# A change to a kernel

A Trainium2 kernel in Tile. Each change is traced through the code before it is run; then its result is given, and at the end why.

## The inputs

From the reference program:

~~~python
D_MODEL = 1024
BATCH = 1
SEQ = 1024
DEPTH = 1
GRID_W = 64
D_MIX = D_MODEL
D_CONV = D_MIX // 2
D_ATTN = D_MIX - D_CONV
HEAD_DIM = 64
N_HEADS = D_ATTN // HEAD_DIM
CONV_WIDTH = 31
NA_ROWS = 8
NA_COLS = 16
D_FF = -(-8 * D_MODEL // (3 * 256)) * 256
D_IN = 2 * D_CONV + 3 * D_ATTN
EPS = 1e-6
kernel_name = "hybrid_conformer_conv_neighbourhood_attn_block"
_drawn_inputs = setup_inputs
def setup_inputs(seed: int = 0) -> dict:
    key = jax.random.key(seed)
    ks = jax.random.split(key, 16)
    f32 = jnp.float32
    n = lambda k, shape, s: (jax.random.normal(k, shape, f32) * s).astype(f32)
    return {
        "x": n(ks[0], (BATCH, SEQ, D_MODEL), 1.0),
        "norm1_g": 1.0 + n(ks[1], (DEPTH, D_MODEL), 0.02),
        "w_in": n(ks[2], (DEPTH, D_MODEL, D_IN), D_MODEL ** -0.5),
        "q_norm_g": 1.0 + n(ks[3], (DEPTH, HEAD_DIM), 0.02),
        "k_norm_g": 1.0 + n(ks[4], (DEPTH, HEAD_DIM), 0.02),
        "rpb": n(ks[5], (DEPTH, N_HEADS, 2 * NA_ROWS - 1, 2 * NA_COLS - 1), 0.1),
        "dw_kernel": n(ks[6], (DEPTH, CONV_WIDTH, D_CONV), CONV_WIDTH ** -0.5),
        "dw_bias": n(ks[7], (DEPTH, D_CONV), 0.02),
        "conv_ln_g": 1.0 + n(ks[8], (DEPTH, D_CONV), 0.02),
        "conv_ln_b": n(ks[9], (DEPTH, D_CONV), 0.02),
        "w_out": n(ks[10], (DEPTH, D_MIX, D_MODEL), D_MIX ** -0.5),
        "norm2_g": 1.0 + n(ks[11], (DEPTH, D_MODEL), 0.02),
        "w_gate": n(ks[12], (DEPTH, D_MODEL, D_FF), D_MODEL ** -0.5),
        "w_up": n(ks[13], (DEPTH, D_MODEL, D_FF), D_MODEL ** -0.5),
        "w_down": n(ks[14], (DEPTH, D_FF, D_MODEL), D_FF ** -0.5),
    }
def setup_inputs(seed=0):
    import zlib
    import numpy as np
    out = dict(_drawn_inputs(seed))
    spreads = {}
    factors = {'norm1_g': 5.151,
     'q_norm_g': 8.0,
     'k_norm_g': 8.0,
     'rpb': 5.783,
     'dw_bias': 11.391,
     'conv_ln_g': 19.796,
     'conv_ln_b': 19.197,
     'norm2_g': 4.093}
    for name, (base, spread) in spreads.items():
        noise = np.random.default_rng([zlib.crc32(name.encode()), seed]).standard_normal(out[name].shape)
        drawn = base * np.exp(spread * noise) if base else spread * noise
        out[name] = __import__('jax').numpy.asarray(drawn.astype(out[name].dtype))
    for name, factor in factors.items():
        out[name] = (out[name] * factor).astype(out[name].dtype)
    return out
~~~

## The kernel

This version passes the check below. Parts that the changes do not touch are left out, as marked.

~~~python
import numpy as np
import concourse.bass as bass
import concourse.tile as tile
from concourse import bacc, bass_utils, mybir
F32 = mybir.dt.float32
F32R = mybir.dt.float32r
AF = mybir.ActivationFunctionType
OP = mybir.AluOpType
PSUM = bass.MemoryType.PSUM
P = 128
D = 1024
S = 1024
KB = D // P
DC = 512
NH = 8
HD = 64
CW = 31
FF = 2816
FB = FF // P
EPS = 1e-6
NEG = -1e30
GW = 64
AR = (11, 12)
SIDE = (16, 17, 18, 19, 20, 21, 22)
WIN = ((0, 23), (8, 31), (24, 31), (40, 24))
NCOL = (23, 31, 24)
# ... lines 27 to 58 left out
def body(tc, a):
    from contextlib import ExitStack
    with ExitStack() as ctx:
        build(ctx, tc, a)
def build(ctx, tc, a):
# ... lines 64 to 66 left out
    sb = ctx.enter_context(tc.tile_pool(name="sb", bufs=1))
    ps = ctx.enter_context(tc.tile_pool(name="ps", bufs=1, space=PSUM))
    ctx.enter_context(tc.manual_schedule())
    dr = ctx.enter_context(tc.tile_pool(name="dr", bufs=1, space=bass.MemoryType.DRAM))
    wide = ExitStack()
    psc = wide.enter_context(tc.tile_pool(name="psc", bufs=1, space=PSUM))
    late_ps = []
    def T(tag, shape, bufs, name, dt=F32):
        return sb.tile(shape, dt, tag=tag, bufs=bufs, name=name)
    def G(name, dt=F32):
        return T("G", [P, 1024], 21, name, dt)
    def R(name):
        return T("R", [P, 1024], 4, name)
    def H(name, dt=F32):
        return T("H", [P, 4096], 7, name, dt)
    def ST(name, dt=F32):
        return T("st", [P, 512], 5, name, dt)
    def SM(name, n=8):
        return T("sm", [P, 8], 12, name)[:, :n]
    def mm(name):
        return ps.tile([P, 512], F32, tag="mm", bufs=4, name=name)
    def tp(name):
        return ps.tile([P, 512], F32, tag="tp", bufs=2, name=name)
    def cv(name):
        return psc.tile([P, 1024], F32, tag="cv", bufs=1, name=name)
    def cx(name):
        return late_ps[0].tile([P, 512], F32, tag="cx", bufs=2, name=name)
    def split(hi, lo, src, sub=(pool,), cast=True):
        if cast:
            act.copy(hi, src)
        n = src.shape[-1] // len(sub)
        for i, eng in enumerate(sub):
            sl = slice(i * n, (i + 1) * n)
            eng.tensor_tensor(*[w[..., sl] for w in (lo, src, hi.bitcast(F32))], OP.subtract)
    def mac(acc, l, r, start, stop):
        (lh, ll), (rh, rl) = l, r
        pe.matmul(acc, lh, rh, start=start, stop=False, skip_group_check=True)
        pe.matmul(acc, lh, rl, start=False, stop=False, skip_group_check=True)
        pe.matmul(acc, ll, rh, start=False, stop=stop, skip_group_check=True)
    def lr(w):
        return w[:, :512], w[:, 512:]
    woven = []
    def weave():
        if woven:
            woven.pop(0)()
    def unravel():
        while woven:
            weave()
    chunks, raws = [], {}
    pos = [0, 0]
    def want(src, name, dst, sub=(pool,)):
        chunks.append((src, name, dst, sub))
    def issue(queue=None):
        if pos[0] < len(chunks):
            src, name, _, _ = chunks[pos[0]]
            if pos[0] not in raws:
                raws[pos[0]] = R(name + "r")
            d = raws[pos[0]]
            if len(src.shape) == 3:
                d = d.rearrange("p (k m) -> p k m", k=src.shape[1])
            sl = slice(512 if name == "wk0" else 0, None)
            (queue or nc.sync).dma_start(d[:, sl], src[:, sl])
            pos[0] += 1
    def take(n=1, ahead=True):
        for _ in range(n):
            i = pos[1]
            while pos[0] <= i:
                issue()
            _, _, dst, sub = chunks[i]
            hi, lo = dst()
            split(hi, lo, raws.pop(i), sub)
            pos[1] += 1
            if ahead and pos[0] < i + 4:
                issue()
# ... lines 141 to 146 left out
        def part(o):
            sl = slice(o, o + w)
            if sub is pool:
                dve.tensor_copy(hi[:, sl], raws[i][:, sl])
            split(hi[:, sl], lo[:, sl], raws[i][:, sl], (sub,), sub is not pool and i + o > 0)
            if o + w == 1024:
                raws.pop(i)
                issue()
        pos[1] += 1
        jobs.extend(lambda o=o: part(o) for o in range(0, 1024, w))
    def g_pair(name, into):
        def dst():
            hl = (G(name + "h", F32R), G(name + "l", F32R))
            into.append(hl)
            return hl
        return dst
    def quad(name, into):
        held, n = [], [0]
        def dst():
            if not held:
                held.append(H(name, F32R))
            o = n[0] * 2048
            n[0] += 1
            hl = (held[0][:, o:o + 1024], held[0][:, o + 1024:o + 2048])
            into.append(hl)
            return hl
        return dst
# ... lines 174 to 186 left out
        def dst():
            if (d, k0 // 4) == (1, 1):
                if not woq:
                    woq.append(H(f"wo{d}{k0}", F32R))
                o = k0 % 4 * 1024
                hl = (woq[0][:, o:o + 1024], woq[0][:, o + 1024:o + 2048])
            else:
                hl = (G(f"wo{d}{k0}h", F32R), G(f"wo{d}{k0}l", F32R))
            for j in range(2):
                wo[d, k0 + j] = [w[:, j * 512:(j + 1) * 512] for w in hl]
            return hl
        return dst
    WO_SUB = {(0, 2): (pool,) * 4, (1, 0): (pool, dve), (1, 2): (pool,) * 4, (1, 4): (pool, dve), (1, 6): (dve, pool)}
# ... lines 200 to 205 left out
    FIRST, SECOND, ALL = slice(0, 256), slice(256, 512), slice(0, 512)
    def load_x(t):
        x_t[t] = G(f"x{t}")
        nc.sync.dma_start(x_t[t], a["x"][t * P:(t + 1) * P, :])
    def load_xt(h, kp, sl):
        if (h, kp) not in xr:
            xr[h, kp] = G(f"xt{h}{kp}").rearrange("p (k s) -> p k s", s=512)
        ks = slice(1, 2) if (h, kp, sl) == (0, 0, FIRST) else slice(0, 2)
        nc.sync.dma_start(xr[h, kp][:, ks, sl], a["xt"][h, kp][:, ks, sl])
# ... lines 215 to 244 left out
    t1 = [dr.tile([NH, 16, 15, ncol], F32, name=f"t1{ty}") for ty, ncol in enumerate(NCOL)]
    tf = {(rh, ty): dr.tile([16, 8, NH, AR[rh] * NCOL[ty]], F32, name=f"tf{rh}{ty}")
          for rh in range(2) for ty in range(3)}
    def rstd_of(ss, scale, name):
        n = ss.shape[-1]
        sd = SM(name + "d", n)
        act.activation(sd, ss, AF.Sqrt, bias=eps, scale=scale)
        r = SM(name + "r", n)
        dve.reciprocal(r, sd)
        return r
    r1 = T("r1", [P, 8], 1, "r1")
    def h_split(h, k, sl):
        src, g = xr[h, k // 2][:, k % 2, sl], g1[:, k:k + 1]
        if h == 0:
            g = xa[:, 256 + k:257 + k]
            if (k, sl) == (0, FIRST):
                src = xa[:, :256]
        hi, lo = [w[:, k, sl] for w in hT[h]]
        act.activation(hi, src, AF.Copy, scale=g)
        dve.scalar_tensor_tensor(lo, src, g, hi.bitcast(F32), OP.mult, OP.subtract)
    def bn_sum(t, ss=None):
        st, mv = T("bn", [P, 2, 6], 2, f"sb{t}"), SM(f"sv{t}", 2)
        ss = SM(f"s1{t}", 1) if ss is None else ss
        for i in range(2):
            dve.bn_stats(st[:, i], x_t[t][:, i * 512:(i + 1) * 512])
        dve.bn_aggr(mv, st)
        dve.scalar_tensor_tensor(ss, mv[:, 0:1], mv[:, 0:1], mv[:, 1:2], OP.mult, OP.add)
        return ss, 1.0
    def sq_sum(t, ss=None):
        ss = SM(f"s1{t}", 1) if ss is None else ss
        act.activation(cv(f"j{t}"), x_t[t], AF.Square, accum_out=ss)
        return ss, 1.0 / D
    def stats1(t):
        root1(t, *(bn_sum if t % 2 else sq_sum)(t))
    def root1(t, ss, scale):
        n = ss.shape[-1]
        sd = SM(f"sd1{t}", n)
        act.activation(sd, ss, AF.Sqrt, bias=eps, scale=scale)
        dve.reciprocal(r1[:, t:t + n], sd)
    rb = []
    def r_rows(h):
        if not rb:
            rb.append(G("rb"))
        pt = tp(f"rb{h}")
        for i in range(4):
            pe.transpose(pt[:, i * P:(i + 1) * P], r1[:, 4 * h + i:4 * h + i + 1].to_broadcast([P, P]), ident)
        dve.tensor_copy(rb[0][:, h * 512:(h + 1) * 512], pt)
    def nat(n, t, bank=mm):
        z = bank(f"z{n}{t}")
        h, o = divmod(t * P, 512)
        for k in range(KB):
            mac(z, [q[:, k, o:o + P] for q in hT[h]],
                [q[:, (k % 2) * 512:(k % 2) * 512 + 512] for q in wn[n][k // 2]], k == 0, k == KB - 1)
            weave()
        return z
    u = []
    def span(t):
        lo, hi = max(0, 15 - t), min(S, S + 15 - t)
        return slice(lo, hi), slice(lo + t - 15, hi + t - 15)
    cs, cr = [], []
    def channel_sum(c):
        if c == 1:
            cs.append(G("cs"))
        if c > 0:
            pool.tensor_tensor(cs[0], u[0][0] if c == 1 else cs[0], u[c][0], OP.add)
    def sum_split(h):
        if h == 0:
            cr.extend([G("crh", F32R), G("crl", F32R), ST("onesr", F32R)[:, :P]])
            dve.tensor_scalar(cr[2], ident, 0.0, 1.0, op0=OP.mult, op1=OP.add)
        split(*[w[:, h * 512:(h + 1) * 512] for w in cr[:2] + cs])
# ... lines 315 to 353 left out
    def side():
        next(sides, None)
    conv = conv_taps()
    def pump(n):
        for _ in range(n):
            if not next(conv, False):
                return
# ... lines 361 to 374 left out
    def head_scale(n, t, z, sd):
        r = SM(f"r{n}{t}")
        dve.reciprocal(r, sd)
        zn = ST(f"zn{n}{t}")
        dve.scalar_tensor_tensor(zn.rearrange("p (h d) -> p h d", d=HD), z.rearrange("p (h d) -> p h d", d=HD),
                                 r1[:, t:t + 1], r[:, :, None].to_broadcast([P, NH, HD]), OP.mult, OP.mult)
        return zn
    def head_T(n, t, zn):
        pt = tp(f"zt{n}{t}")
        for c in range(4):
            pe.transpose(pt[:, c * P:(c + 1) * P], zn[:, c * P:(c + 1) * P], ident)
        if n == 0:
            q5 = qT.rearrange("p c (h b j i) -> p c h b j i", h=2, b=4, j=16)
            p5 = pt.rearrange("p (c i b j) -> p c i b j", c=4, i=2, j=16)
            for i in range(2):
                act.activation(q5[:, :, t // 4, :, :, 2 * (t % 4) + i], p5[:, :, i], AF.Copy, scale=qgs)
        else:
            act.activation(kT[:, :, t * P:(t + 1) * P], pt.rearrange("p (c s) -> p c s", s=P), AF.Copy, scale=kg)
    vd = dr.tile([S, 512], F32, name="vd")
    def value_out(t, z):
        vs = ST(f"vs{t}")
        act.activation(vs, z, AF.Copy, scale=r1[:, t:t + 1])
        nc.scalar.dma_start(vd[t * P:(t + 1) * P, :], vs)
    pend = []
    def step(post=None, n_taps=4):
        todo = pend[:]
        pend.clear()
        if post is not None:
            pend.append(post)
        behind()
        for f in todo:
            f(n_taps)
        if not todo:
            pump(n_taps)
        side()
    def head_post(n, t, z, lag=7):
        def f(n_taps):
            sd = head_sq(n, t, z)
            pump(2 + {(1, 5): 3, (0, 1): 2}.get((n, t), 0))
            zn = head_scale(n, t, z, sd)
            pump(1)
            woven.extend([lambda: None] * lag)
            woven.append(lambda: head_T(n, t, zn))
        return f
# ... lines 419 to 426 left out
        def gate(n_taps):
            sg = accs["sg"] = ST(f"sg{c}{h}")
            row = rb[0][:, h * 512:(h + 1) * 512]
            dve.tensor_tensor(sg, acc, row, OP.mult)
            act.activation(sg, sg, AF.Sigmoid)
            pump(2 if (c, h) == (1, 0) else 1)
            dve.tensor_tensor(sg, sg, row, OP.mult)
            pump(n_taps - 2)
        def val(n_taps):
            if h == 0:
                u.append([G(f"u{c}"), False])
            dve.tensor_tensor(u[c][0][:, h * 512:(h + 1) * 512], acc, accs["sg"], OP.mult)
            u[c][1] = h == 1
            pump(3)
        step((gate, val)[part])
    aside_dma = []
    zd = dr.tile([4, 2, 512], F32, name="zd")
# ... lines 444 to 449 left out
        def fill1(ty):
            n = 15 * NCOL[ty]
            nc.sync.dma_start(t1[ty].rearrange("h j u b -> (h j) (u b)"), neg[:, :n])
        def fill2(rh, ty):
            n = (3 if ty != 1 else 2) * AR[rh] * NCOL[ty]
            for o in range(0, NH * AR[rh] * NCOL[ty], n):
                w = min(n, NH * AR[rh] * NCOL[ty] - o)
                nc.sync.dma_start(tf[rh, ty].rearrange("j i h c -> (j i) (h c)")[:, o:o + w], neg[:, :w])
        def run(ty, j):
            b0, shift = ((max(j - 8, 0), 15), (j, 7), (min(j, 8), 7))[ty]
            o = b0 - j + shift
            nc.sync.dma_start(t1[ty][:, j, :, b0:b0 + 16], a["rpb"][:, :, o:o + 16])
        def rows_of(rh, ty, i):
            ncol = NCOL[ty]
            a0 = max(i - 4, 0) if rh == 0 else min(i, 4)
            u0 = a0 - i + (7 if rh == 0 else 3)
            nc.sync.dma_start(tf[rh, ty][:, i, :, a0 * ncol:(a0 + 8) * ncol],
                              t1[ty][:, :, u0:u0 + 8, :].rearrange("h j u b -> j h (u b)"))
# ... lines 468 to 476 left out
    def behind(n=6):
        for _ in range(n):
            if aside_dma:
                aside_dma.pop(0)()
    def project(n, t, post):
        z = nat(n, t)
        step(post(n, t, z))
    zs = [mm(f"z1{t}") for t in range(4)]
    def four(kp, js, ts):
        for j, t in ((j, t) for j in js for t in ts):
            k = 2 * kp + j
            mac(zs[t], [q[:, k, t * P:(t + 1) * P] for q in hT[0]],
                [q[:, j * 512:(j + 1) * 512] for q in wn[1][kp]], k == 0, k == KB - 1)
    def first_two(j):
        for part in range(2):
            for t in range(2):
                hi, lo = [q[:, j, t * P:(t + 1) * P] for q in hT[0]]
                wh, wl = [q[:, j * 512:(j + 1) * 512] for q in wn[1][0]]
                if part == 0:
                    pe.matmul(zs[t], hi, wh, start=j == 0, stop=False, skip_group_check=True)
                    pe.matmul(zs[t], lo, wh, start=False, stop=False, skip_group_check=True)
                else:
                    pe.matmul(zs[t], hi, wl, start=False, stop=False, skip_group_check=True)
# ... lines 500 to 519 left out
    ss = SM("s123", 2)
    stats1(0)
    sq_sum(2, ss[:, 0:1])
    stats1(1)
    root1(2, ss, sq_sum(3, ss[:, 1:2])[1])
    for t in range(4):
        four(3, (0, 1), (t,))
        if t < 3:
            head_post(1, t, zs[t], 2)(4)
    for q in range(4):
        load_xt(1, q, ALL)
    for t in range(4, 8):
        load_x(t)
    take(1)
    r_rows(0)
    head_post(1, 3, zs[3], 2)(4)
    for at_, k in zip((3, 4, 6, 7), range(4)):
        woven[at_] = lambda k=k: h_split(1, k, ALL)
    accs = {}
    glu_step(0, 0, 0, accs)
    for k in range(4, KB):
        h_split(1, k, ALL)
    ss = SM("s14", 4)
    for t in range(4, 8):
        bn_sum(t, ss[:, t - 4:t - 3])
    act.activation(ss, ss, AF.Sqrt, bias=eps)
    dve.reciprocal(r1[:, 4:], ss)
    glu_step(0, 0, 1, accs)
    accs = {}
    glu_step(0, 1, 0, accs)
    glu_step(0, 1, 1, accs, lambda _: r_rows(1))
    for t in range(4, 8):
        project(1, t, head_post)
        if t in (4, 6):
            take()
        if t == 4:
            bias_tables()
    for c in range(1, 4):
        for h in range(2):
            accs = {}
            for part in range(2):
                glu_step(c, h, part, accs)
                if c < 3 and part == 0 or c == 3 and (h, part) != (1, 1):
                    take(2 if c == 3 and h == part == 0 else 1)
    for t in range(8):
        project(0, t, head_post)
        if t % 2 == 0:
            take()
    def table(rh, ty):
        n = AR[rh] * NCOL[ty]
        src = tf[rh, ty].rearrange("j i h c -> (j i) (h c)")
        if rh == 0 and ty == 0:
            parts = [(G(f"tab{k}")[:, :4 * n], 4 * k) for k in range(2)]
        else:
            parts = [(H(f"tab{rh}{ty}")[:, :NH * n], 0)]
        heads = []
        for w, h0 in parts:
            nc.sync.dma_start(w, src[:, h0 * n:h0 * n + w.shape[-1]])
            heads += [w[:, o:o + n] for o in range(0, w.shape[-1], n)]
        return heads
    vwt, vw = {}, {}
    def value_rows(w, at_, g, src, n):
        m = n if n % 8 == 0 else 16
        for o in range(0, n, m):
            e = min(n, o + m)
            nc.sync.dma_start(w[at_ + o:at_ + e, g, :], src[o:e])
    def whole(n):
        return -(-n // 32) * 32
    def load_vw(cb, *gs):
        c0, ncol = WIN[cb]
        if (cb, gs[0] // 2) not in vwt:
            vwt[cb, gs[0] // 2] = G(f"vw{cb}{gs[0]}").rearrange("p (g d) -> p g d", d=512)
        w = vwt[cb, gs[0] // 2]
        v4 = vd.rearrange("(g r c) d -> r c g d", r=4, c=GW)
        for r in range(4):
            value_rows(w, r * ncol, slice(gs[0] % 2, gs[-1] % 2 + 1), v4[r, c0:c0 + ncol, gs[0]:gs[-1] + 1, :], ncol)
        n = whole(4 * ncol)
        if n > 4 * ncol:
            nc.sync.dma_start(w[4 * ncol:n, gs[0] % 2:gs[-1] % 2 + 1, :], zd[:n - 4 * ncol, :len(gs), :])
        for g in gs:
            vw[cb, g] = w[:, g % 2, :]
    def load_first():
        c0, ncol = WIN[0]
        w = vwt["first"] = G("vwf").rearrange("p (g d) -> p g d", d=512)
        for r in range(AR[0]):
            for g in range(2):
                a0, a1 = max(r * ncol, g * P), min((r + 1) * ncol, g * P + P)
                if a0 < a1:
                    t = r * GW + c0 + a0 - r * ncol
                    value_rows(w, a0 - g * P, g, vd[t:t + a1 - a0, :], a1 - a0)
        n = AR[0] * ncol - P
        nc.sync.dma_start(w[n:whole(n), 1, :], zd[:whole(n) - n, 0, :])
    k4 = kT.rearrange("p c (r w) -> p c r w", w=GW)
    order = [(rh, cb) for cb in (0, 3, 1, 2) for rh in range(2)]
    tab, et, es, pTs, os_, sums, pp, mx, cvs = {}, {}, {}, {}, {}, {}, {}, {}, {}
    at = []
    def width(s_):
        rh, cb = order[s_]
        return AR[rh] * WIN[cb][1]
    def groups(s_):
        n, m = width(s_), P if s_ == 0 else 4 * WIN[order[s_][1]][1]
        return [slice(o, min(o + m, n)) for o in range(0, n, m)]
    def score_mm(i):
        s_, hp = divmod(i, 4)
        rh, cb = order[s_]
        t = rh * 4 + cb
        c0, ncol = WIN[cb]
        bank = cx if i > 0 and i % 2 == 0 else mm
        out = []
        for hh in range(2):
            s = bank(f"s{i}{hh}")[:, :width(s_)]
            pe.matmul(s, qT[hh * HD:(hh + 1) * HD, hp, t * P:(t + 1) * P],
                      k4[hh * HD:(hh + 1) * HD, hp, rh * 4:rh * 4 + AR[rh], c0:c0 + ncol], start=True, stop=True)
            out.append(s)
        return out
    def score_max(i, hh, s):
        s_, hp = divmod(i, 4)
        rh, cb = order[s_]
        if i not in es:
            et[i] = G(f"e{i}").rearrange("p (h n) -> p h n", h=2)
            n, gs = width(s_), groups(s_)
            es[i] = et[i][:, :, :n]
            end = gs[-1].start + whole(gs[0].stop)
            if n < end:
                pool.memset(et[i][:, :, n:end], 0.0)
            sums[i] = SM(f"rs{i}", 2)
        mx[i, hh] = SM(f"mx{i}{hh}", 1)
        dve.tensor_tensor_reduce(out=es[i][:, hh], in0=s[hh], in1=tab[rh, cb][2 * hp + hh], scale=-1.0,
                                 scalar=3.0e38, op0=OP.add, op1=OP.min, accum_out=mx[i, hh])
    def score_exp(i, hh):
        e = es[i][:, hh]
        act.activation(e, e, AF.Exp, bias=mx.pop((i, hh)), scale=-1.0, accum_out=sums[i][:, hh:hh + 1])
    def both(i, s):
        for hh in range(2):
            score_max(i, hh, s)
            score_exp(i, hh)
    def score_norm(i):
        rs = sums.pop(i)
        dve.reciprocal(rs, rs)
        for hh in range(2):
            pool.tensor_scalar(es[i][:, hh], es[i][:, hh], rs[:, hh:hh + 1], 1.0, op0=OP.mult, op1=OP.mult)
    def flip(i):
        pp[i] = [(mm if i % 2 else cx)(f"p{i}{r}") for r in range(2)]
        gs = groups(i // 4)
        m = whole(gs[0].stop)
        for hh in range(2):
            for g, k in enumerate(gs):
                for r, pt in enumerate(pp[i]):
                    q, o = slice(r * 64, r * 64 + 64), (hh * len(gs) + g) * 64
                    pe.transpose(pt[:m, o:o + 64], et[i][q, hh, k.start:k.start + m], ident[q, q])
    def flip_out(i, r, eng=None):
        gs = groups(i // 4)
        m, n = whole(gs[0].stop), len(gs) * P
        w = et[i].rearrange("p h n -> p (h n)")[:m, :2 * n].rearrange("p (r n) -> p r n", r=2)
        v = w.rearrange("p r (h g q) -> p r h g q", h=2, q=64)
        pTs[i] = [v[:, :, h] for h in range(2)]
        (eng.tensor_copy if eng else act.copy)(w[:, r], pp[i][r][:m, :n])
    def weigh(i):
        s_, hp = divmod(i, 4)
        rh, cb = order[s_]
        if hp == 0:
            os_[s_] = tp(f"o{s_}").rearrange("p (c q) -> p c q", c=4)
        gs = groups(s_)
        for g, k in enumerate(gs):
            n = whole(k.stop - k.start)
            v = vwt["first"][:, g, :] if s_ == 0 else vw[cb, rh + g]
            for hh in range(2):
                c = (2 * hp + hh) * HD
                pe.matmul(os_[s_][hh * HD:(hh + 1) * HD, hp], v[:n, c:c + HD], pTs[i][hh][:n, :, g],
                          start=g == 0, stop=g == len(gs) - 1)
    def half(name):
        w = H(name, F32R).rearrange("p (w k s) -> p w k s", w=2, s=512)
        return w[:, 0], w[:, 1]
    def at_of(s_):
        rh, cb = order[s_]
        return [w[:, :, cb * P:cb * P + P] for w in at[rh]]
    def evac(s_, lo=False):
        if not at:
            at.extend(half(f"at{h}") for h in range(2))
        h, l = at_of(s_)
        if lo:
            dve.tensor_tensor(l, os_[s_], h.bitcast(F32), OP.subtract)
        else:
            act.copy(h, os_[s_])
    def value(t):
        z = nat(2, t, mm if t < 6 else tp)
        step(lambda n_taps: (value_out(t, z), pump(n_taps)))
    jobs = []
    def load_window(cb):
        load_vw(cb, 0, 1)
        load_vw(cb, 2, 3)
    for t in range(6):
        value(t)
        if t == 2:
            while aside_dma:
                behind()
            tab[0, 0] = table(0, 0)
        if t == 3:
            tab[1, 0] = table(1, 0)
            tab[0, 3] = table(0, 2)
    act.activation(warm, eps, AF.Exp)
    s0 = score_mm(0)
    both(0, s0)
    pump(200)
    value(6)
    load_first()
    load_vw(0, 1)
    load_vw(0, 2)
    step()
    score_norm(0)
    wide.close()
    late_ps.append(ctx.enter_context(tc.tile_pool(name="psd", bufs=1, space=PSUM)))
    def second():
        s = [score_mm(i) for i in (1, 3, 2)]
        both(1, s[0])
        both(3, s[1])
        score_norm(1)
        both(2, s[2])
        score_norm(2)
    woven.extend([lambda: None, second] + [lambda: None] * 3 + [lambda: flip(0), lambda: flip(1)])
    value(7)
    flip_out(0, 0)
    flip_out(0, 1, dve)
    step()
    load_vw(0, 3)
    load_vw(3, 0, 1)
    tab[1, 3] = table(1, 2)
    load_vw(3, 2, 3)
    xd = dr.tile([KB, P, S], F32, name="xd")
    cm, xT, acc = [], {}, {}
    OUTER, INNER = "outer", "inner"
    def cols(w, sel):
        if sel == OUTER:
            return w.rearrange("p (b q) -> p b q", b=4)[:, 0:4:3]
        return w[:, P:3 * P] if sel == INNER else w
    def proj(m, h, ks, sel=None, every=1):
        out = cols(acc[m, h], sel)
        for n, k in enumerate(ks):
            r = [cols(w[:, k % 4], sel) for w in (cm if k < 4 else at)[h]]
            mac(out, [w[:, m % 4 * P:m % 4 * P + P] for w in wo[m // 4, k]], r, k == 4 and sel != INNER, k == 3)
            if n % every == every - 1:
                weave()
    cw = {}
    def of(c, h):
        return u[c][0][:, h * 512:(h + 1) * 512]
    def conv_mean(h):
        cw["m", h] = tp(f"mr{h}")
        for n, w in enumerate(cr[:2]):
            pe.matmul(cw["m", h], cr[2], w[:, h * 512:(h + 1) * 512], start=n == 0, stop=n == 1)
    def conv_dev(h):
        sq = []
        for c in range(4):
            w = of(c, h)
            dve.scalar_tensor_tensor(w, cw["m", h], -1.0 / 512, w, OP.mult, OP.add)
            sq.append(ST(f"sd{h}{c}"))
            act.activation(sq[c], w, AF.Square)
            if (h, c) == (0, 1):
                pool.tensor_tensor(sq[0], sq[0], sq[1], OP.add)
        if h == 1:
            dve.tensor_tensor(sq[0], sq[0], sq[1], OP.add)
        dve.tensor_tensor(sq[2], sq[2], sq[3], OP.add)
        dve.tensor_tensor(sq[0], sq[0], sq[2], OP.add)
        cw["s", h] = sq[0]
    def column_rstd(r, pt, w, n):
        for t in range(4):
            pe.transpose(pt[:, t * P:(t + 1) * P], w[:, t * P:(t + 1) * P], ident)
        dve.tensor_reduce(r, pt.rearrange("p (t c) -> p t c", c=P), mybir.AxisListType.X, OP.add)
        act.activation(r, r, AF.Sqrt, bias=eps, scale=1.0 / n)
        dve.reciprocal(r, r)
    def conv_var(h):
        pt = tp(f"vs{h}")
        cw["v", h] = SM(f"cv{h}", 4)
        column_rstd(cw["v", h], pt, cw["s", h], DC)
    def conv_rows(h):
        cw["r", h] = tp(f"vr{h}")
        for t in range(4):
            pe.transpose(cw["r", h][:, t * P:(t + 1) * P], cw["v", h][:, t:t + 1].to_broadcast([P, P]), ident)
    cn = {}
    def conv_norm(h, c):
        cn[h, c] = ST(f"cn{h}{c}")
        o, w, r = cn[h, c], of(c, h), cw["r", h]
        dve.tensor_tensor(o.rearrange("p (b j i) -> p b j i", b=4, j=16), w.rearrange("p (i b j) -> p b j i", b=4, j=16),
                          r.rearrange("p (i b j) -> p b j i", b=4, j=16), OP.mult)
    def conv_silu(h, c):
        w = cn[h, c]
        act.activation(w, w, AF.Silu, bias=lnb[:, c:c + 1], scale=lng[:, c:c + 1])
        split(cm[h][0][:, c], cm[h][1][:, c], w, (dve,))
    def load_xT(m):
        xT[m] = G(f"xT{m}")
        nc.sync.dma_start(xT[m], a["xp"][m])
    def resid(m, h):
        w = xT[m][:, h * 512:(h + 1) * 512]
        dve.tensor_tensor(w, acc[m, h], w, OP.add)
        nc.sync.dma_start(xd[m][:, h * 512:(h + 1) * 512], w)
    def fill(m, *ks):
        if not acc:
            act.activation(warm, eps, AF.Sqrt)
        if (m, 0) not in acc:
            acc[m, 0] = mm(f"pj{m}0")
        proj(m, 0, ks, OUTER)
    for i in range(4, 32, 2):
        if i == 4:
            tab[0, 1] = tab[0, 2] = table(0, 1)
        if i == 8:
            tab[1, 1] = tab[1, 2] = table(1, 1)
        if i in (8, 12):
            load_window(i // 6)
        if i in (14, 22):
            take_parts(jobs)
        sc = score_mm(i + 1)
        if i > 4:
            flip(i - 3)
        sa = score_mm(i)
        flip_out(i - 3, 0)
        score_max(i + 1, 0, sc)
        score_norm(i - 2 if i > 4 else 3)
        score_max(i + 1, 1, sc)
        score_exp(i + 1, 0)
        score_exp(i + 1, 1)
        score_max(i, 0, sa)
        score_max(i, 1, sa)
        score_exp(i, 0)
        flip_out(i - 3, 1, dve)
        score_norm(i + 1)
        if i % 4 == 2 and i > 6:
            evac(i // 4 - 2, True)
        if jobs:
            jobs.pop(0)()
        if i > 4:
            weigh(i - 5)
        weigh(i - 4)
        flip(i - 2)
        flip_out(i - 2, 0)
        flip_out(i - 2, 1, dve)
        score_exp(i, 1)
        if i % 4 == 0 and i > 4:
            evac(i // 4 - 2)
    flip(29)
    flip_out(29, 0)
    score_norm(30)
    flip_out(29, 1, dve)
    fill(0, 4, 5)
    sum_split(0)
    weigh(27)
    weigh(28)
    evac(6)
    evac(6, True)
    for i in (31, 30):
        flip(i)
        flip_out(i, 0)
        flip_out(i, 1, dve)
    fill(0, 6, 7)
    conv_mean(0)
    sum_split(1)
    fill(1, 4, 5, 6, 7)
    conv_dev(0)
    cm += [half(f"cm{h}") for h in range(2)]
    slots = {0: lambda: ([weigh(i) for i in (29, 30, 31)], evac(7), evac(7, True)), 3: lambda: conv_var(0),
             4: lambda: (conv_mean(1), conv_dev(1)), 6: lambda: (conv_rows(0), conv_norm(0, 0)), 12: lambda: conv_var(1),
             18: lambda: conv_rows(1),
             19: lambda: (act.activation(warm, eps, AF.Silu), [conv_norm(0, c) for c in (1, 2, 3)],
                          conv_silu(0, 0), conv_norm(1, 0))}
    woven.extend(slots.get(n, lambda: None) for n in range(20))
    ATTN, CONV = (4, 5, 6, 7), (0, 1, 2, 3)
    take()
    for m in range(2):
        proj(m, 0, ATTN, INNER, 2)
    take()
    while pos[0] < min(len(chunks), pos[1] + 4):
        issue()
    for m in range(2, 4):
        acc[m, 0] = mm(f"pj{m}0")
        proj(m, 0, ATTN)
    acc[0, 1], acc[1, 1] = cx("pj01"), cx("pj11")
    proj(0, 1, ATTN)
    proj(1, 1, ATTN)
    for m in range(4):
        load_xT(m)
    later = [(0, c) for c in range(1, 4)] + [(1, c) for c in range(4)]
    woven.extend(lambda q=q: (conv_norm(1, q[1]) if q[0] == 0 else None, conv_silu(*q)) for q in later)
    for k in CONV:
        for m in range(4):
            proj(m, 0, (k,), None, 1 + (m + 1) % 2)
            if (k, m) == (3, 0):
                resid(0, 0)
            if (k, m) in ((1, 3), (3, 0)):
                take()
    for m in range(4, 8):
        load_xT(m)
    for m in range(1, 3):
        take()
        resid(m, 0)
    resid(3, 0)
    ssum, rn, rows = {}, {}, {}
    def square(m, h, eng=pool):
        sq = ST(f"sq2{m}{h}")
        act.activation(sq, xT[m][:, h * 512:(h + 1) * 512], AF.Square)
        if h not in ssum:
            ssum[h] = sq
        else:
            eng.tensor_tensor(ssum[h], ssum[h], sq, OP.add)
    def token_sums(h):
        rn[h] = SM(f"r2{h}r", 4)
        column_rstd(rn[h], tp(f"ss{h}"), ssum[h], D)
    def token_rows(h):
        rows[h] = tp(f"rw{h}")
        for t in range(4):
            pe.transpose(rows[h][:, t * P:(t + 1) * P], rn[h][:, t:t + 1].to_broadcast([P, P]), ident)
    def norm2(k, h):
        w = xT[k][:, h * 512:(h + 1) * 512]
        dve.scalar_tensor_tensor(w, w, g2[:, k:k + 1], rows[h], OP.mult, OP.mult)
    HK, QF = KB // 2, FB // 2
    raw_gu, top, tsum = {}, {}, {}
    def load_gu(i, j):
        if i < FB:
            raw_gu[i, j] = R(f"gu{i}{j}")
            nc.sync.dma_start(raw_gu[i, j], a["gu"][ms[i], j])
    tqs = {}
    def tq_slot(name, q, dt=F32):
        if name not in tqs:
            tqs[name] = H(name, dt)
        return tqs[name][:, q * 1024:(q + 1) * 1024]
    ON_POOL = {("S3", 0), ("S3", 3), ("A22", 1), ("S4", 3), ("S1", 2), ("S1", 3), (3, 2), (3, 4),
               (4, 2), (4, 4), (5, 1), (0, "m4"), (0, "m5"), (1, "m6")}
    ON_DVE = {(3, "m3"), (3, "m7"), (2, "m5"), (4, "m3"), (4, "m5"), (4, "m7"), (5, "m5"), (5, "m6")}
    QUAD_DVE = {("m1", 6, "P1"), ("m2", 6, "P1"), ("m2", 8, "P1"), ("m1", 4, "P6"), ("m1", 8, "P6"), ("m2", 8, "P7")}
    TOK_POOL, TOK_DVE = {("m2", 1), ("m2", 3)}, {("m1", 2), ("m2", 2), ("m2", 4)}
    def t_sums(i, ns):
        (b11, b21), (b12, b22) = lr(raw_gu[i, 0]), lr(raw_gu[i, 1])
        for n in ns:
            if n in (1, 3):
                if i > 1:
                    tsum[i, n // 2] = G(f"ts{i}{n}")
                else:
                    tsum[i, n // 2] = tq_slot("tqa", 2 * i + n // 2)
            o = lr(tsum[i, (n - 1) // 2])[(n - 1) % 2]
            l, r = ((b12, b11), (b22, lr(tsum[i, 0])[0]), (b22, b12), (b21, lr(tsum[i, 0])[1]))[n - 1]
            (pool if (i, n) in ON_POOL else dve).tensor_tensor(o, l, r, OP.subtract)
    ORDER = ("m1", "m6", "m7", "m2", "m5", "m4", "m3")
    ms = [m + h * QF for m in range(QF) for h in range(2)]
    products = [(i, p) for i0 in (0, 2) for p in ("m1", "m2") for i in (i0, i0 + 1)]
    products += [(i, p) for p in ("m7", "m4", "m6", "m5", "m3") for i in range(2)]
    PARTS = {"m1": {-7: ("P1", "P6"), -5: ("P2", "P5", "P7"), -3: ("P3", "P4")},
             "m2": {-1: ("P1", "P6"), 0: ("P2", "P5", "P7"), 2: ("P3", "P4")}}
    FIRST_I = {"m1": 4, "m2": 6}
    parted = lambda i, p: i >= FIRST_I.get(p, FB)
    products += [(i, p) for i in range(2, FB) for p in ORDER if not parted(i, p) and (i > 3 or p not in ("m1", "m2"))]
    starts = {i: products.index((i, "m6")) for i in range(2, FB, 2)}
    parts_at = {}
    for i, n0 in starts.items():
        for m, at_ in PARTS.items():
            for o, g in at_.items() if parted(i, m) else ():
                parts_at.setdefault(n0 + o, []).append((m, i, g))
    LEAD = {"load": 2, "P1": -2, "P6": -2, "P7": -2, "P4": -1}
    EARLY = [(i, p) for i0, ps_ in ((0, ("m1", "m2", "m7", "m4", "m6", "m5")), (2, ("m1", "m2")), (0, ("m3",))) for p in ps_
             for i in (i0, i0 + 1)]
    tasks = [(EARLY.index(ip) if ip in EARLY else n, ip) for n, ip in enumerate(products)]
    for n, gs in parts_at.items():
        for m, i, g in gs:
            tasks += [(n - LEAD[q] - 0.5, (m, i, q)) for q in (("load",) if "P1" in g else ()) + g if q in LEAD]
    tasks.sort(key=lambda w: w[0])
    quad, raw4, sum4 = {}, {}, {}
    def prep_part(m, i, p):
        j, o, sub = (m, i), 512 * (m == "m2"), dve if (m, i, p) in QUAD_DVE else pool
        if p == "load":
            raw4[j] = G(f"qr{i}{m}")
            for b in range(2):
                nc.sync.dma_start(raw4[j][:, b * 512:(b + 1) * 512], a["gu"][ms[i + b], 0][:, o:o + 512])
            return
        w = raw4[j]
        w11, w12, w21, w22 = [w[:, o:o + 256] for o in range(0, 1024, 256)]
        if p == "P1":
            quad[j, 0] = lr(G(f"qa{i}{m}", F32R))
            split(*quad[j, 0], w[:, :512], (sub,))
        elif p == "P6":
            sum4[j] = G(f"qs{i}{m}")
            s1, s2, s3, s4 = [sum4[j][:, o:o + 256] for o in range(0, 1024, 256)]
            for o, l, r, op in ((s1, w21, w22, OP.add), (s2, s1, w11, OP.subtract),
                                (s3, w11, w21, OP.subtract), (s4, w12, s2, OP.subtract)):
                dve.tensor_tensor(o, l, r, op)
            quad[j, 1] = lr(G(f"qb{i}{m}", F32R))
            split(*quad[j, 1], sum4[j][:, :512], (sub,))
        elif p == "P7":
            quad[j, 2] = lr(G(f"qc{i}{m}", F32R))
            split(*quad[j, 2], sum4[j][:, 512:], (sub,))
        else:
            t = ST(f"qd{i}{m}", F32R)
            quad[j, 3] = t[:, :256], t[:, 256:]
            split(*quad[j, 3], w22, (pool,))
    tok_raw, tok4, tmp4, pair_sl = {}, {}, {}, [None]
    TOK_AT = {1: (0, 0), 2: (1, 1), 3: (0, 1), 4: (1, 0)}
    def quarter_of(m, q):
        k, c = divmod(q, 2)
        k = 2 * k + HK * (m == "m2")
        return [w[:, k:k + 2, c * 256:c * 256 + 256] for w in h2]
    def tok_sum(m, n):
        g, c = TOK_AT[n]
        if (m, g) not in tok_raw:
            tok_raw[m, g] = G(f"qt{m}{g}").rearrange("p (c k s) -> p c k s", c=2, s=256)
        for k in range(2):
            x11, x12, x21, x22 = [xT[2 * q + k + HK * (m == "m2")][:, e:e + 256] for q in range(2) for e in (0, 256)]
            s1, s2 = [tok_raw[m, TOK_AT[w][0]][:, TOK_AT[w][1], k] if (m, TOK_AT[w][0]) in tok_raw else None for w in (1, 2)]
            l, r = {1: (x12, x11), 3: (x22, x12), 2: (x22, s1), 4: (x21, s2)}[n]
            (pool if (m, n) in TOK_POOL else dve).tensor_tensor(tok_raw[m, g][:, c, k], l, r, OP.subtract)
    def tok_split(m, n):
        g, c = TOK_AT[n]
        if n == 4:
            tok4[m, n] = quarter_of(m, 1)
        else:
            t = G(f"qT{n}{m}", F32R).rearrange("p (w k s) -> p w k s", w=2, s=256)
            tok4[m, n] = [t[:, 0], t[:, 1]]
        split(*tok4[m, n], tok_raw[m, g][:, c], (dve if (m, n) in TOK_DVE else pool,))
    TOK = {17: [(tok_split, "m1", 2)], 18: [(tok_split, "m1", 1)], 19: [(tok_split, "m1", 3)], 21: [(tok_split, "m1", 4)],
# ... lines 1033 to 1093 left out
    def block(r, k):
        return xT[k % HK + HK * (r[1] == "2")][:, 512 * (r[0] == "2"):512 * (r[0] == "2") + 512]
# ... lines 1096 to 1112 left out
    def lefts(n, first=None, upto=HK):
        for k in range(HK + 1):
            if k < HK:
                first(k) if first else left(n, k, "sum")
            if 0 < k <= upto:
                left(n, k - 1, "split")
    def h2_one(k):
        norm2(k, 0)
        split(h2[0][:, k], h2[1][:, k], xT[k][:, :512])
# ... lines 1122 to 1147 left out
    sd = dr.tile([QF, P, 7 * 512], F32, name="sd")
    LEFT = {"m1": "A11", "m2": "A12", "m3": "S4", "m4": "A22", "m5": "S1", "m6": "S2", "m7": "S3"}
# ... lines 1150 to 1166 left out
    def gate2(i, acc):
        dve.tensor_tensor(acc, acc, u2[i], OP.add)
        act.activation(acc, acc, AF.Silu)
    def up2(i, r, acc):
        dve.tensor_tensor(r, acc, r, OP.mult)
        keep(i, 1, r)
# ... lines 1173 to 1210 left out
            def f(n):
                o, x, y, op = ((s1, g21, g22, OP.add), (s2, s1, g11, OP.subtract),
                               (s3, g11, g21, OP.subtract), (s4, g12, s2, OP.subtract))[n]
                dve.tensor_tensor(o, x, y, op)
                if n in (1, 3):
                    nc.sync.dma_start(sd[k][:, n // 2 * 1024:n // 2 * 1024 + 1024], q[n // 2])
            extra.extend(lambda n=n: f(n) for n in range(4))
    seen, extra = set(), []
    SEQ = ("m1", "m2", "m6", "m5", "m7", "m3", "m4")
    COL = {"m1": 4, "m2": 5, "m6": 1, "m5": 0, "m7": 2, "m3": 3, "m4": 6}
    items = [(p, k) for p in SEQ for k in range(QF)]
    wd, sraw, blk, t2, ops, om = {}, {}, {}, {}, {}, {}
    def load_wd(k, h):
        if k not in wd:
            if k < 18:
                wd[k] = G(f"wd{k}")
            else:
                if k == 18:
                    om["wd"] = H("wdh")
                wd[k] = om["wd"][:, (k - 18) * 1024:(k - 17) * 1024]
        nc.sync.dma_start(wd[k][:, h * 512:(h + 1) * 512], a["wd"][k, :, h * 512:(h + 1) * 512])
# ... lines 1232 to 1246 left out
    def t2_at(k):
        if 0 not in t2:
            t2[0] = H("t2")
        return (t2[0] if k < 8 else om["m1"])[:, k % 8 * 512:k % 8 * 512 + 512]
# ... lines 1251 to 1274 left out
    def prep_items(n):
        for _ in range(n):
            prep_item(n_prep[0])
            n_prep[0] += 1
    after = {1: lambda: (act.activation(warm, eps, AF.Silu), [norm2(k, 1) for k in range(HK)], lefts("S3", upto=2)),
             3: lambda: [left("S3", k, "split") for k in (2, 3)],
             4: lambda: lefts("A22", first=lambda k: norm2(k + HK, 1)),
             5: lambda: lefts("S2"),
             6: lambda: [left("S1", k, "sum cast") for k in range(HK)],
             7: lambda: left("S1", 0, "sub"),
# ... lines 1285 to 1323 left out
    GA = [mm(f"A{t}d") for t in range(4)]
    GB = [tp("B0d"), tp("B1d"), cx("B2d"), cx("B3d")]
    res = {}
    def load_res(p, t):
        tok, d = {"m2": (0, 0), "m3": (0, 1), "m4": (1, 0), "m7": (1, 1)}[p]
        res[p, t] = ST(f"res{p}{t}")
        nc.sync.dma_start(res[p, t], xd[4 * d + t][:, tok * 512:(tok + 1) * 512])
    def store(p, t, w, queue=None, o=0):
        tok, d = {"m2": (0, 0), "m3": (0, 1), "m4": (1, 0), "m7": (1, 1)}[p]
        o += tok * 512
        (queue or (nc.scalar if p == "m4" else nc.sync)).dma_start(a["out"][4 * d + t][:, o:o + w.shape[-1]], w)
    def quarter(w, o, t):
        return w[:, o + t * 512:o + t * 512 + 512]
# ... lines 1337 to 1356 left out
    def add_res(p, t):
        w = {"m7": quarter(om["u"], 2048, t), "m3": quarter(om["m1"], 2048, t), "m4": quarter(om["u"], 0, t)}[p]
        pool.tensor_tensor(w, w, res[p, t], OP.add)
    def down(n, t):
        p, k = items[n]
        acc, q = (GA if p in ("m1", "m2", "m7", "m4") else GB)[t], ops[n]
        mac(acc, [q[:, 2 + h, t * P:(t + 1) * P] for h in range(2)], [q[:, h] for h in range(2)],
            k == 0 and p in ("m1", "m6", "m7"), k == QF - 1)
# ... lines 1365 to 1397 left out
def kernel(**inputs):
# ... lines 1399 to 1401 left out
    for k, v in arrays.items():
        ins[f"in_{k}"] = v
        aps[k] = nc.dram_tensor(f"in_{k}", v.shape, mybir.dt.from_np(v.dtype), kind="ExternalInput").ap()
    aps["out"] = nc.dram_tensor("out_0_dram", (KB, P, S), F32, kind="ExternalOutput").ap()
# ... lines 1406 to 1411 left out
~~~

## The check

Each version is built for the chip and then run in the instruction-level simulator with its race detector on. The run must end, and the outputs must be finite and agree with the reference within bounds. A version can fail by a data race, a semaphore race, a deadlock, NaN or inf, wrong values, a read of memory that it has not written, or a refusal by the build. The simulator fills memory that was never written with NaN and refuses most reads of bytes that still belong to an earlier tile. Tile gives a tile its slot at its first write; tiles of one tag take their slots in the order in which the code first writes them, while other ready work may be reordered; a deadlock over slots is found when the kernel is built. The race detector takes semaphore waits and drains, with what follows from them, as order. Queue order serves between TensorE's matmuls and transposes, except in the row-tile case below; on another engine it does not order a compute instruction's write after an earlier compute instruction's read, whatever the distance. It also counts as data races, when nothing orders them, two engines on one PSUM bank and 32-partition quadrant, reads included; two matmuls from different row tiles of one tiling mode into one bank and quadrant; and two Pool instructions in which different Q7 cores both read or both write the same 16 partitions, the cores being counted from each operand's start partition. A wait on an engine's compute instruction covers its earlier compute instructions. Most reads of SBUF or PSUM bytes last written under another tensor's name are refused, padding included.

## Change 1, to the kernel above

~~~diff
--- before.py
+++ after.py
@@ -717,6 +717,10 @@
         if t == 3:
             tab[1, 0] = table(1, 0)
             tab[0, 3] = table(0, 2)
+        if t == 4:
+            tab[1, 3] = table(1, 2)
+        if t == 5:
+            tab[0, 1] = tab[0, 2] = table(0, 1)
     act.activation(warm, eps, AF.Exp)
     s0 = score_mm(0)
     both(0, s0)
@@ -742,9 +746,7 @@
     flip_out(0, 1, dve)
     step()
     load_vw(0, 3)
-    load_vw(3, 0, 1)
-    tab[1, 3] = table(1, 2)
-    load_vw(3, 2, 3)
+    load_window(3)
     xd = dr.tile([KB, P, S], F32, name="xd")
     cm, xT, acc = [], {}, {}
     OUTER, INNER = "outer", "inner"
@@ -818,8 +820,6 @@
             acc[m, 0] = mm(f"pj{m}0")
         proj(m, 0, ks, OUTER)
     for i in range(4, 32, 2):
-        if i == 4:
-            tab[0, 1] = tab[0, 2] = table(0, 1)
         if i == 8:
             tab[1, 1] = tab[1, 2] = table(1, 1)
         if i in (8, 12):
~~~

### Trace

1. The diff, in order.
 - Value loop, `t == 4`: adds `tab[1, 3] = table(1, 2)`, one tag H tile written by a sync DMA from `tf[1, 2]`.
 - Value loop, `t == 5`: adds `tab[0, 1] = tab[0, 2] = table(0, 1)`, another H tile, from `tf[0, 1]`.
 - After `value(7)`: drops the old `table(1, 2)`; `load_window(3)` replaces the two `load_vw(3, ...)` calls.
 - Head loop: drops the `i == 4` table.
 No bank, hand-made semaphore or shape changes.

2. `load_window(3)` runs `load_vw(3, 0, 1)` then `load_vw(3, 2, 3)`: the same calls and the same two G tiles, in the same order. Only the table DMA between them is gone. This hunk is equivalent.

3. Are the DRAM tables complete at the new places? The bodies that fill `aside_dma` are partly left out, but at `t == 2` the loop `while aside_dma: behind()` empties the list. Every queued fill of `tf` is therefore written in the code before `t == 4`, and Tile tracks the dependency from it to the table read. The widths fit: `table(1, 2)` takes 8*12*24 = 2304 columns and `table(0, 1)` takes 8*11*31 = 2728, both under 4096. DMA between DRAM and SBUF is legal on sync.

4. Who holds the seven H slots? Each is 4096*4 = 16384 bytes per partition. Printed tag sizes: G 21*4096 = 86016, R 4*4096 = 16384, H 7*16384 = 114688, st 5*2048 = 10240, sm 12*32 = 384. The sum is 227712, against 224 KiB = 229376, leaving 1664 bytes before r1, bn and the constants. Another 16 KiB tile outside H therefore has no room.

5. Which unprinted tiles need 16 KiB? `hT[h]` is a hi and a lo, each indexed `w[:, k, sl]` with k to 7 and 512 columns; the bitcast to F32 shows 4-byte elements. That is 8*512*4 = 16384 each, two H tiles per half and four in all. `kT` and `qT` have 4 column blocks of 1024, 16384 bytes each in the file's only printed float types. Their declarations are left out, yet only H can hold them by step 4.

6. The value loop by hand. `nat` picks `h, o = divmod(t * P, 512)`.
 - t = 0: reads `hT[0]`.
 - t = 3: last reader of `hT[0]`, so two slots free up. `tab[1, 0]` and `tab[0, 3]` take two. Live: `hT[1]` 2, kT, qT, two tables = 6. A seventh could be a weight quad; its wiring is not printed.
 - t = 4: `hT[1]` is being read. `tab[1, 3]` is written; live 7 at best.
 - t = 5: `tab[0, 1]` needs an eighth.

7. Can anything be released before that eighth write? `hT[1]` is read by `value(6)` and `value(7)`. kT and qT are read by `score_mm` to the end. `tab[1, 0]` is first read at i = 4 to 7, `tab[0, 3]` at 8 to 11, `tab[1, 3]` at 12 to 15. None has its last reader ahead of the write. In the old code the same tables came after `value(7)`: at i = 4 the live set was kT, qT and four tables, six in total; with `tab[1, 1]` and at0 at i = 8, after `tab[1, 0]` had finished, exactly seven. The tag is sized to the old order.

8. Could the table DMA simply be delayed until `value(7)` releases `hT[1]`? `woven` before `value(7)` has seven entries; flip(1) is the last and runs after k = 6. The k = 7 `mac` on `hT[1]` follows it on TensorE, and the Trainium skill says matmuls start and complete in program order. flip(1) reads `et[1]`, a G tile first written in `second`. Code order for tag G puts vwf and the window tiles ahead of `et[1]`, and those are filled by sync DMAs written behind `table(0, 1)`. With the kernel's `manual_schedule()` keeping that order, the loop closes: H slot, sync queue, G order, `et[1]`, flip(1), last read of `hT[1]`, H slot. Only a scheduler that moved the later work past the blocked DMA would escape; how freely it may do so is not printed.

9. Weighing. Data sources, shapes and the reordered window loads are sound. The decisive place is the first write of `tab[0, 1]` at t = 5, an eighth live H tile in seven slots, or that of `tab[1, 3]` one trip earlier if a weight quad is still held. The expected first failure is a slot deadlock found by the build, before values or races matter. The remaining doubt is the scheduler's freedom under manual order.

Verdict before the run: it deadlocks (chance of passing: 9 in 100).

### Result

The version deadlocked.

~~~text
DeadlockException: Deadlock detected!
Tile tab01_2053 (needed by I-2054, InstDMACopy from kernel.py::577) is waiting for a slot of tag 'H' of pool 'sb' (bufs=7); all of that tag's slots are held by hT10_70, hT11_71, kT_125, qT_124, tab02_1982, tab10_1980, tab12_2019.
Tile p00_2218 (needed by I-2220, InstMatmult from kernel.py::669) is waiting for a slot of tag 'cx' of pool 'psd' (bufs=2); all of that tag's slots are held by s20_2169, s21_2171.
If the tiles on a line above must be live at the same time, raise bufs= for their tag or give some of them another tag.
  line 1406, in kernel: with tile.TileContext(nc) as tc:
~~~

## Trying a fix

Steps 6 to 8 found it. `tab01_2053` is the eighth H tile; `bufs=7` is filled by hT10, hT11, kT, qT, tab02, tab10 and tab12. Only the `t == 5` table must move behind `value(7)`, which frees hT1; tab12 already has a slot, so `t == 4` stays.

~~~diff
--- before.py
+++ after.py
@@ -720,6 +720,4 @@
         if t == 4:
             tab[1, 3] = table(1, 2)
-        if t == 5:
-            tab[0, 1] = tab[0, 2] = table(0, 1)
     act.activation(warm, eps, AF.Exp)
     s0 = score_mm(0)
@@ -747,4 +745,5 @@
     step()
     load_vw(0, 3)
+    tab[0, 1] = tab[0, 2] = table(0, 1)
     load_window(3)
     xd = dr.tile([KB, P, S], F32, name="xd")
~~~

At its new place `table(0, 1)` waits only for work written before it, so nothing behind its DMA on the sync queue is needed for the slot. Six H tiles are then live, and the tag's order of first writes is the old one. The `cx` line should go too, as s20 and s21 wait on G tiles behind that queue. The remaining risk is in the left-out lines: a weight tile holding a slot at `t == 4`, though the message lists none. Chance of passing: 90 in 100.

The patched version passed the check.

The run confirms that the build gets past the slot deadlock and that the check's values and races hold; the patched version was not run on a chip. The patch cures the fault and gives up only the `t == 5` prefetch of `table(0, 1)`, so that table no longer loads during the value loop. That s20 and s21 "wait on G tiles" is a likely reading of the code, which the message does not name.

## Why change 1 failed

The deciding rule is from the check's text: a tile gets its slot at its first write, in code order within a tag, and a deadlock over slots is found at the build. Before the change, `table(0, 1)` was called at `i == 4`, after `value(7)`. The last read of `hT[1]` was thus written ahead of the load that needed its slot, and did not depend on that load.

On a chip. The build stops while the instructions are being ordered, so no program exists and nothing reaches a chip.

The trace in hindsight. Steps 6 to 8 decided it, and they hold: the table at t = 5 is one tile too many, no holder can be released before its write, and the last `hT[1]` read depends on work behind it.

Step 8 led the loop through `flip(1)`; the message shows the block one woven entry earlier, at `flip(0)`, on tag cx. Steps 5 and 6 inferred unprinted declarations. The holder list settles them: `kT`, `qT` and both tiles of `hT[1]` are in H, and no weight quad held a slot, so the table at `t == 4` was placed. The named doubt, a scheduler that moves work past the blocked DMA, is settled too: it did not escape the block. The patched version keeps that table at `t == 4` and passes.

To carry over. When a load is hoisted above the last reader of other tiles with the same tag, count the tag's live tiles at the new first write. If they exceed `bufs`, ask whether enough holders reach their last reader without depending in any way, for example through data, queue order that `manual_schedule()` keeps, slot order or another tag's slots, on the hoisted load or on work that waits behind it. If too few do, the build finds a deadlock; if enough do, the load only waits.
